# A change to a kernel

A Trainium2 kernel in raw Bass. Each change is traced through the code before it is run; then its result is given, and at the end why.

## The inputs

From the reference program:

~~~python
D_MODEL = 2048
BATCH = 1
SEQ = 1024
DEPTH = 1
MIX_WIDTH = D_MODEL
HEAD_DIM = 64
BLOCK = 128
ROPE_THETA = 10000.0
EPS = 1e-6
NEG_INF = -1e30
A_WIDTH = MIX_WIDTH // 2
A_VDIM = 2 * HEAD_DIM
A_HEADS = A_WIDTH // A_VDIM
A_SUB = HEAD_DIM
B_WIDTH = MIX_WIDTH - A_WIDTH
B_HEADS = B_WIDTH // HEAD_DIM
B_KV_HEADS = B_HEADS // 8
B_GROUP = B_HEADS // B_KV_HEADS
WINDOW = 128
SPLIT_SIZES = (
    A_HEADS * 2 * A_SUB,
    A_HEADS * 2 * A_SUB,
    A_WIDTH,
    A_WIDTH,
    B_HEADS * HEAD_DIM,
    B_KV_HEADS * HEAD_DIM,
    B_KV_HEADS * HEAD_DIM,
    B_WIDTH,
)
PROJ_WIDTH = sum(SPLIT_SIZES)
SPLIT_IDX = tuple(int(i) for i in np.cumsum(SPLIT_SIZES)[:-1])
kernel_name = "hymba_diffattn_swa_sinks_layer"
_drawn_inputs = setup_inputs
def setup_inputs(seed: int = 0) -> dict:
    key = jax.random.key(seed)
    ks = jax.random.split(key, 16)
    f32 = jnp.float32
    x = jax.random.normal(ks[0], (BATCH, SEQ, D_MODEL), f32)
    positions = jnp.broadcast_to(jnp.arange(SEQ, dtype=jnp.int32), (BATCH, SEQ))
    gain = lambda k, shape: 1.0 + 0.05 * jax.random.normal(k, shape, f32)
    return {
        "x": x,
        "positions": positions,
        "norm_w": gain(ks[1], (DEPTH, D_MODEL)),
        "w_in": jax.random.normal(ks[2], (DEPTH, D_MODEL, PROJ_WIDTH), f32) * D_MODEL ** -0.5,
        "q_norm_a": gain(ks[3], (DEPTH, A_SUB)),
        "k_norm_a": gain(ks[4], (DEPTH, A_SUB)),
        "lambda_q1": 0.1 * jax.random.normal(ks[5], (DEPTH, A_SUB), f32),
        "lambda_k1": 0.1 * jax.random.normal(ks[6], (DEPTH, A_SUB), f32),
        "lambda_q2": 0.1 * jax.random.normal(ks[7], (DEPTH, A_SUB), f32),
        "lambda_k2": 0.1 * jax.random.normal(ks[8], (DEPTH, A_SUB), f32),
        "subln_w": gain(ks[9], (DEPTH, A_VDIM)),
        "q_norm_b": gain(ks[10], (DEPTH, HEAD_DIM)),
        "k_norm_b": gain(ks[11], (DEPTH, HEAD_DIM)),
        "sinks": 0.5 * jax.random.normal(ks[12], (DEPTH, B_HEADS), f32),
        "w_out": jax.random.normal(ks[13], (DEPTH, MIX_WIDTH, D_MODEL), f32) * MIX_WIDTH ** -0.5,
    }
def setup_inputs(seed=0):
    import zlib
    import numpy as np
    out = dict(_drawn_inputs(seed))
    spreads = {}
    factors = {'q_norm_a': 2.742,
     'k_norm_a': 3.454,
     'lambda_q1': 200.0,
     'lambda_q2': 2.994,
     'lambda_k2': 4.603,
     'subln_w': 3.179,
     'q_norm_b': 8.0,
     'k_norm_b': 8.0,
     'sinks': 200.0}
    for name, (base, spread) in spreads.items():
        noise = np.random.default_rng([zlib.crc32(name.encode()), seed]).standard_normal(out[name].shape)
        drawn = base * np.exp(spread * noise) if base else spread * noise
        out[name] = __import__('jax').numpy.asarray(drawn.astype(out[name].dtype))
    for name, factor in factors.items():
        out[name] = (out[name] * factor).astype(out[name].dtype)
    return out
~~~

## The kernel

This version passes the check below. Parts that the changes do not touch are left out, as marked.

~~~python
import math
from contextlib import ExitStack
import concourse.bass as bass
import numpy as np
from concourse import mybir
F32 = mybir.dt.float32
F32R = mybir.dt.float32r
I32 = mybir.dt.int32
ALU = mybir.AluOpType
ACT = mybir.ActivationFunctionType
AX = mybir.AxisListType.X
P = 128
D = 2048
S = 1024
HD = 64
HALF = HD // 2
NR = S // P
KT = D // P
AH = 8
BC = 4
# ... lines 21 to 29 left out
NQ_IN = 4 * (2 + 4 * (AH + BC))
N_AT_A = [1, 1, 1, 1, 2, 2, 2, 2]
KINDS = "A" * AH + "B" * BC
PHASES = [(0, 1), (1, 6), (7, 1), (8, 1), (9, 1), (10, 1), (11, 1), (12, 1)]
SP_PHASES = [(0, 1), (1, 5), (6, 1), (7, 1), (8, 1), (9, 1), (10, 1), (11, 1), (12, 1)]
HALF_K = KT // 2
LEFTS = ["S3", "A12", "S2", "S1", "S4", "A22"]
LEFT_AT = {"A11": (0, 0), "S3": (0, 512), "A12": (HALF_K, 0), "S2": (HALF_K, 512), "S1": (0, 0), "S4": (HALF_K, 0), "A22": (0, 512)}
# ... lines 38 to 40 left out
OUT_TILES = [(g, kk) for g in range(len(GROUPS)) for kk in range(HALF_K)]
STORED = [g for g, (x, n) in enumerate(GROUPS) if x in OUT_OF]
NQ_OUT = NQ_IN + 8
RING_LOADS = {3: (4, 5), 6: (6, 7)}
RING_SPLITS = {0: (3,), 6: (4, 5), 8: (6, 7), 14: (8, 9)}
# ... lines 46 to 56 left out
def sum_steps(first, s):
    if first == AH:
        return [("S3", s // 2, s % 2)]
    if first < len(KINDS) and first > AH:
        kk, m = 2 * (first - AH - 1) + (s > 9), s - (11 if s > 9 else 4)
        return [("S", kk, m)] if m in (0, 2, 3, 4, 5) else []
    return []
def split_at(j):
    return [(x, j - f) for x, f in SPLIT_AT.items() if 0 <= j - f < HALF_K]
def left_seq(x, kk):
    return LOADED_LEFT.index(x) * 4 + kk // 2
def kind(it):
    return KINDS[it] if 0 <= it < len(KINDS) else None
def proj_kind(it):
    return "O" if it == len(KINDS) else kind(it)
def tile_desc(c, p):
    k, c = c
    if k == "O":
        return dict(kind=k, p=p, T=26 + 2 * BC + p, GT=0, norm=False, turned=False)
    if k == "A":
        return dict(unit=c, p=p, kind=k, T=c * 3 + (2 + min(p, 3)), K=c * 2 + (1 + p), GT=c, w=p,
                    norm=p < 2, turned=p < 3)
    return dict(unit=c, p=p, kind=k, T=c * 2 + (26 - 2 * AH + min(p, 2)), K=c * 2 + (17 - 2 * AH + p),
                GT=c * 2 + (8 - 2 * AH + max(p - 2, 0)), w=2, norm=p < 2, turned=p < 2)
KV_TILES = [dict(kind="kv", p=0, T=0, K=0, GT=0, w=3, norm=True, turned=False),
            dict(kind="kv", p=1, T=1, K=1, GT=0, w=3, norm=False, turned=False)]
# ... lines 83 to 88 left out
def uses_of(first_it):
# ... lines 90 to 92 left out
    for s in range(16):
        i = s // 2
        turned = []
        if s % 4 < 2 and s >= 4:
            p = s // 4 - 1
            if proj and tile_desc((proj, 0), p)["turned"]:
                turned.append(("PT", p, s % 2))
        if s % 2 == 0:
            out += turned
            k, j = (cur, i - 1) if i >= 1 else (prev, NR - 1)
            if k:
                out += [("AT", j, m) for m in range(2 if k == "B" else N_AT_A[j])]
        else:
# ... lines 106 to 109 left out
            if i + 1 < NR and cur or i + 1 == NR and nxt:
                out.append(("T", (i + 1) % NR))
# ... lines 112 to 115 left out
    for it in range(-1, 13):
# ... lines 117 to 120 left out
def use_number(name, it, first_it):
    return BASE[first_it] + uses_of(first_it).index(name) + (it - first_it) * len(uses_of(first_it))
def bank_of(name, first_it):
    return (BASE[first_it] + uses_of(first_it).index(name)) % 2
def qk_split(i, it, first):
    if i:
        return use_number(("T", i), it, first) + 1
# ... lines 128 to 148 left out
def decoder_layer(nc, x, positions, norm_w, w_in, q_norm_a, k_norm_a, lambda_q1, lambda_k1,
# ... lines 150 to 163 left out
    with ExitStack() as ctx:
        def sb(name, shape, dt=F32):
            return ctx.enter_context(nc.sbuf_tensor(name, shape, dt))
        def sem(name):
            return ctx.enter_context(nc.semaphore(name))
        hT_hi = sb("hT_hi", [P, KT, S], F32R)
        hT_lo = sb("hT_lo", [P, KT, S], F32R)
        w_raw = sb("w_raw_sb", [P, 2, 512])
        w_hi = sb("w_hi_sb", [P, 4, 512], F32R)
        w_lo = sb("w_lo_sb", [P, 4, 512], F32R)
# ... lines 174 to 190 left out
        with nc.sbuf_tensor("w_kv_hi", [P, 4, 512], F32R) as w_kv_hi:
            pass
        tbuf = sb("w_out_sums", [P, 4, 512])
# ... lines 194 to 218 left out
        ps_a = ctx.enter_context(nc.psum_tensor("ps_a", [P, 4, 512], F32))
        ps_b = ctx.enter_context(nc.psum_tensor("ps_b", [P, 4, 512], F32))
        p_proj = [ps_a[:, 0, :], ps_a[:, 1, :]]
        p_s = ps_a[:, 2:4, :]
        p_tr = [ps_b[:, 0, :], ps_b[:, 1, :]]
        p_o = ps_b[:, 2, :]
        p_tmp = ps_b[:, 3, :]
        half_rows = [slice(0, HD), slice(HD, P)]
        def kv_sums(b):
            return ps_a[:, 2 * b:2 * b + 2, :].rearrange("p a (r c) -> p (a r) c", r=2)
        kv_raw = [a.rearrange("p a b -> p (a b)") for a in (w_raw[:, :, :], gate_y[:, :, :])]
        kv_raw += [stage_rows[:, 0:1024], stage_rows[:, 1024:2048]]
        def kv_part(Q):
            return kv_raw[Q // 2][:, (Q % 2) * 512:(Q % 2) * 512 + 512]
        def kv_weights(a, a_kv, Q):
            return a[:, Q, :] if Q < 4 else a_kv[:, Q - 4, :]
        names = """consts k_zeros ident_ready par_in lam_in lam_sum lam_exp pos_in ang rope_arg rope_ready
            x_sq x_pow x_scaled x_hi norm_in ones_ready norm_spread norm_copied kv_summed kv_read kv_lo_pool
            w_hi_ready w_lo_ready w_used
            tp_done tp_free sq_ready ss_ready norm_chain rs_ready
# ... lines 239 to 244 left out
        sm = {n: sem("s_" + n) for n in names}
# ... lines 246 to 270 left out
        def proj_tile(it, first, s):
            nxt = proj_kind(first + 1)
            if not nxt:
                return None, None, tile_desc(("O", 0), 3)
            p = s // 4
            d = tile_desc((nxt, it + 1), p)
            u = (it + 1) * 4 + (2 + p)
            if p:
                before = tile_desc((nxt, it + 1), p - 1)
            elif first == -1:
                before = KV_TILES[1]
            else:
                before = tile_desc((kind(first), it), 3)
            return d, u, before
        def y_time(first, s):
# ... lines 286 to 291 stand in the diff
        def norm_block_back(it, first, s, back):
            tb = turned_before(it, first, s - back) if s >= back else None
            return tb if tb and tb[0]["norm"] and tb[2] == 1 else None
        def turned_before(it, first, s):
            d, u, before = proj_tile(it, first, s)
            if s % 4 > 1 or not before["turned"] or d is None and s > 1:
                return None
            name = ("PT", "before", s) if s < 2 else ("PT", s // 4 - 1, s % 2)
            return before, name, s % 2
        @block.sync
        def _(sp):
            def load_x(r):
                wait(sp, sm["tp_done"], 4 * (r - 2))
                sp.dma_start(x_raw[r % 3], x2[r * P:(r + 1) * P, :]).then_inc(x_in[r % 3], 16)
# ... lines 306 to 315 left out
            def load_ring(R):
                Q, n, kk = NQ_IN + R, R // 4, R % 4
                wait(sp, sm["w_lo_ready"], Q - 1)
                sp.dma_start(w_raw[:, Q % 2, :], w_out[0, kk * P:(kk + 1) * P, n * 512:(n + 1) * 512])\
                  .then_inc(w_in_sem[Q % 2], 16)
            def load_held(n):
                if n:
                    sp.wait_ge(sm["p1_summed"], 2)
                else:
                    sp.wait_ge(sm["w_used"], NQ_IN)
                    sp.wait_ge(sm["w_copied"], 16 * AH)
                for c in range(2):
                    r, k = (4 + 2 * c) * P, KT - 4 + 2 * c
                    src = scr_w[r - 512:r - 512 + 2 * P, n * 512:(n + 1) * 512].rearrange("(k p) t -> p k t", p=P)
                    sp.dma_start(hT_lo[:, k:k + 2, 512:1024].bitcast(F32), src).then_inc(p1w_in[c], 16)
            def load_w_out(j):
# ... lines 332 to 334 left out
                (x, n), Q = GROUPS[g], NQ_OUT + j
                r = slice(kk * P, (kk + 1) * P)
# ... lines 337 to 343 left out
                wait(sp, sm["w_lo_ready"], Q - 1)
                sp.dma_start(w_raw[:, Q % 2, :], src).then_inc(w_in_sem[Q % 2], 16)
# ... lines 346 to 349 left out
            def load_left(x, pair):
                lo, hi = 2 * pair, 2 * pair + 2
                if x == "S3":
                    sp.wait_ge(sm["s3_stored"], 16 * HALF_K)
                elif x in STORED_SUM:
                    sp.wait_ge(sm["s_stored"], 16 * hi)
                else:
                    y_stored(hi - 1 + (0 if x == "A11" else HALF_K))
                if x in ("S1", "S4", "A22"):
                    sp.wait_ge(sm["w_used"], NQ_OUT + HALF_K * {"S1": 0, "A22": 2, "S4": 4}[x])
                else:
                    sp.wait_ge(sm["w_used"], NQ_IN - 4 + (LEFT_AT[x][0] + hi - 1) // 4 + 1)
# ... lines 362 to 369 left out
                sp.dma_start(hT_lo[:, k + lo:k + hi, t:t + 512].bitcast(F32), src.rearrange("(k p) t -> p k t", p=P))\
# ... lines 371 to 383 left out
            def load_rows(kk, b):
                sp.wait_ge(sm["s3_stored"], 16 * HALF_K)
                wait(sp, sm["s_stored"], 16 * kk)
                y_stored(HALF_K + kk)
# ... lines 388 to 410 left out
            def load_ahead(it, first, s):
                if first == len(KINDS) - 1:
                    if s in HELD_LOADS:
                        load_held(HELD_LOADS[s])
                    for R in RING_LOADS.get(s, ()):
                        load_ring(R)
# ... lines 417 to 431 left out
            def store_rows(d, b, n):
                src = rows[:, b, :]
                if d["norm"]:
                    wait(sp, rst_ready[b], d["K"] + 1)
# ... lines 436 to 438 left out
                elif d["kind"] == "O":
                    wait(sp, pp_copied[b], d["T"] + 1)
# ... lines 441 to 444 left out
                else:
                    wait(sp, sm["tp_free"], n + 1)
                t, p = slice(b * 512, (b + 1) * 512), d["p"]
                c = slice(p * P, (p + 1) * P)
                if d["kind"] == "A":
                    dst = scr_a[bass.ds(d["unit"], 1), t, c].rearrange("a (r t) c -> t (a r) c", r=4)
                elif d["kind"] == "B":
# ... lines 452 to 459 left out
            def load_step(nk, unit, i):
# ... lines 461 to 469 left out
                t = slice(i * P, (i + 1) * P)
# ... lines 471 to 488 left out
            def load_gate(st):
                i, unit = st["i"], st["unit"]
                t = slice(i * P, (i + 1) * P)
# ... lines 492 to 503 left out
            def store_y(st, it, first):
                i = st["i"]
                t = slice(i * P, (i + 1) * P)
                if st["k"] == "A":
                    wait(sp, sm["tp_free"], use_number(("YT", i), it, first) + 1)
# ... lines 509 to 546 left out
            def body(it, first):
                for s in range(16):
# ... lines 549 to 555 left out
                    if first == len(KINDS) and s == 1:
# ... lines 557 to 566 left out
                    if s % 2 == 0:
                        if cur and i + 1 < NR and not (first == len(KINDS) - 1 and i):
# ... lines 569 to 571 left out
                        if back2 and back2["k"] == "B" and not (first == len(KINDS) and s == 2):
# ... lines 573 to 577 left out
                    if first == len(KINDS) - 1 and s % 2 and i + 2 < NR:
# ... lines 579 to 583 left out
                    if tb and not norm_block_back(it, first, s, 0):
                        store_rows(tb[0], tb[2], use_number(tb[1], it, first))
# ... lines 586 to 609 left out
                    if s == 0 and AH < first <= len(KINDS):
                        if first == AH + 1:
                            store_s3(HALF_K - 1)
                        else:
                            store_s(2 * (first - AH - 1) - 1)
                    if first == len(KINDS) and s == 1:
                        load_left("A12", 3)
                    if first == len(KINDS) and s == 2:
# ... lines 618 to 622 left out
                        sp.wait_ge(sm["o_read"], 2 * NR * len(KINDS))
                    if first == len(KINDS) and s == 3:
                        sp.wait_ge(sm["tp_done"], use_number(("AT", NR - 1, 1), it, first) + 1)
# ... lines 626 to 662 left out
            e = len(STORED) - 1
            for r in range(4):
                sp.wait_ge(sm["out_ready"], 4 * (len(GROUPS) - 3) + r + 1)
                sp.dma_start(part(out2, e)[:, r], x_buf[e % 2][:, r * 512:(r + 1) * 512]).then_inc(out_st[e % 2], 16)
            for b in range(2):
                sp.wait_ge(out_st[b], 32 * (len(STORED) // 2) + (32 if b else 0))
                sp.wait_ge(gstored[b], 16 * (AH + 2 * BC))
                sp.wait_ge(ystored[b], 8 * NR * (AH + 2 * BC))
        @block.scalar
        def _(act):
            def split_w(Q, b4, w=512):
                wait(act, w_in_sem[b4 % 2], (Q - b4) * 8 + (16 * (b4 // 2 + 1) - 64))
                wait(act, sm["w_used"], Q - 7 if isinstance(Q, int) and Q < 12 else Q - 3)
                act.activation(w_hi[:, b4, 0:w], w_raw[:, b4 % 2, 0:w], ACT.Copy).then_inc(sm["w_hi_ready"], 1)
            def split_kv(Q):
                act.wait_ge(w_kv_in[Q // 2], 16)
                act.activation(kv_weights(w_hi, w_kv_hi, Q), kv_part(Q), ACT.Copy).then_inc(sm["w_hi_ready"], 1)
            def square_x(r):
                act.wait_ge(x_in[r % 3], 16 * (r // 3 + 1))
                act.activation(hT_lo[:, :, r * P:(r + 1) * P], x_raw[r % 3].rearrange("p (k t) -> p k t", k=KT),
                               ACT.Square, accum_out=ss_x[:, r:r + 1]).then_inc(sm["x_sq"], 1)
            def kv_out(b):
                wait(act, sm["w_used" if b else "kv_summed"], 8 if b else 1)
                if b:
                    wait(act, sm["ss_ready"], b)
                act.activation(gate_y[:, 0, :].rearrange("p (r c) -> p r c", r=4), kv_sums(b)[:, :, 0:P], ACT.Square)\
                   .then_inc(sm["sq_ready"], 1)
                act.activation(stage[:, b, :].rearrange("p (r c) -> p r c", r=4), kv_sums(b)[:, :, P:2 * P], ACT.Copy)\
                   .then_inc(pp_copied[b], 2)
            act.dma_start(tbuf[0:1, :, :].rearrange("p a t -> p (a t)"), norm_w[0:1, :]).then_inc(sm["norm_in"], 16)
# ... lines 693 to 699 stand in the diff
                    act.wait_ge(sm["tp_done"], 4 * r + g + 1)
                    act.activation(hT_hi[:, 4 * g:4 * g + 4, r * P:(r + 1) * P],
                                   ps_b[:, g, :].rearrange("p (k t) -> p k t", k=4), ACT.Copy)\
                       .then_inc(sm["x_hi"], 1)
                if r + 2 < NR:
                    square_x(r + 2)
                if r == 6:
                    act.wait_ge(sm["rope_arg"], 2)
                    act.activation(cos_t[:, :, :], cos_t[:, :, :], ACT.Sin).then_inc(sm["rope_ready"], 1)
                    act.activation(sin_t[:, :, :], sin_t[:, :, :], ACT.Sin).then_inc(sm["rope_ready"], 1)
            kv_out(0)
            act.wait_ge(sm["lam_sum"], 1)
            act.activation(neg_lam[:, 2:4], neg_lam[:, 0:2], ACT.Exp).then_inc(sm["lam_exp"], 1)
            for Q in range(8, 10):
                split_w(Q, Q % 4)
            kv_out(1)
            def stage_free(before, b, it, first):
                if before is KV_TILES[1]:
                    wait(act, stored[b], 32)
                elif before["kind"] == "O":
                    wait(act, stored[b], (before["T"] + 1) * 16)
                elif before["turned"]:
                    n = use_number(("PT", before["p"], b), it, first)
                    wait(act, sm["tp_free"], n + 1)
# ... lines 724 to 743 left out
            def held_high(g):
                act.wait_ge(p1w_in[g % 4 // 2], 16 * (g // 4 + 1))
                act.activation(held(hT_hi, g), held(hT_lo, g).bitcast(F32), ACT.Copy).then_inc(sm["p1w_hi"], 1)
            def square_heads(d, n, bank, b):
                wait(act, sm["tp_done"], n + 1)
                wait(act, sm["norm_chain"], d["K"] * 6 + 3 * b)
                act.activation(p_tmp, p_tr[bank], ACT.Square).then_inc(sm["sq_ready"], 1)
# ... lines 751 to 753 left out
            def body(it, first):
                Q0 = (it + 1) * 16 + 8
                for s in range(16):
                    i = s // 2
                    d, u, before = proj_tile(it, first, s)
                    last = first == len(KINDS) - 1
                    if last:
                        for R in RING_SPLITS.get(s, ()):
                            split_w(NQ_IN + R, R % 4)
                        for g in HELD_SPLITS.get(s, ()):
                            held_high(g)
                    elif d:
                        split_w(Q0 + (s + 2), (s + 2) % 4)
                    t = y_time(first, s)
                    a11_high(*{14: (0, 1), 16: (4, 5), 18: (6, 7)}.get(t, ()))
                    for k in S3_HIGHS.get(s, ()) if last else ():
                        high_of("S3", k)
                    if d:
                        if s % 4 == 3 and not last:
                            evacuate(d, before, u, it, first)
                    elif s < 4:
                        for j in range(4 * s + 2, 4 * s + 6):
                            if j == 8:
                                second_b(step_at(i - 1, it, first))
                            split_w(NQ_OUT + j, j % 4)
# ... lines 779 to 785 left out
                    if tb and tb[0]["norm"]:
                        square_heads(tb[0], use_number(tb[1], it, first), bank_of(tb[1], first), tb[2])
                    if s % 2 == 0:
# ... lines 789 to 792 left out
                        if back1:
                            wait(act, sm["pv_done"], back1["G"])
                            for m, (lo, hi) in enumerate(at_spans(back1)):
                                name = ("AT", back1["i"], m)
                                wait(act, sm["tp_done"], use_number(name, it, first) + 1)
                                act.activation(aT_hi[:, lo:hi], p_tr[bank_of(name, first)][:, 0:hi - lo],
                                               ACT.Copy).then_inc(sm["at_hi"], 1)
                        for g in HELD_SPLITS_LATE.get(s, ()) if last else ():
                            held_high(g)
                        if s == 14 and last:
                            evacuate(d, before, u, it, first)
                        if cur and cur["k"] == "A":
                            exp_a(cur, 0)
                        elif cur and (not last or s == 14):
                            exp_b(cur, it - AH)
                    else:
                        if cur and cur["k"] == "A":
                            exp_a(cur, 1)
                        if back1 and back1["k"] == "A":
                            wait(act, sm["pv_done"], back1["G"] + 1)
                            act.activation(o_sb[:, P:2 * P], p_o[:, P:2 * P], ACT.Copy).then_inc(sm["o_second"], 1)
                        elif back1 and d and not last:
                            second_b(back1)
                        nk = cur["k"] if cur and i + 1 < NR else kind(first + 1) if i + 1 == NR else None
# ... lines 817 to 823 stand in the diff
                            hi_v(cur, it)
                        if last and s % 4 == 3 and s < 15:
                            evacuate(d, before, u, it, first)
                        if last and s < 15:
                            exp_b(cur, it - AH)
                        if back1 and last:
                            second_b(back1)
                        if back1 and back1["k"] == "A":
                            wait(act, sm["o_read"], back1["G"] * 2 + 2)
                            act.activation(p_o[:, 2 * P:3 * P], o_sb[:, 0:P], ACT.Square,
                                           scale=inv_sum[:, back1["i"] % 2, 0:1], accum_out=ss_o[:, 2:3])\
                               .then_inc(sm["o_squared"], 1)
                        if cur:
                            if not last or s == 15:
                                hi_v(cur, it)
                        if t == 15:
                            split_w(NQ_IN + 2, 2)
                            a11_high(2, 3)
            def high_of(x, k):
                act.wait_ge(left_in[left_seq(x, k)], 16)
                act.activation(operand(hT_hi, x, k), operand(hT_lo, x, k).bitcast(F32), ACT.Copy)\
# ... lines 845 to 848 left out
            def out_work(j):
                for x, kk in split_at(j):
                    high_of(x, kk)
                for g in range(2):
                    r = j - (8 * (g + 1) + 3)
                    if 0 <= r < 4:
                        act.wait_ge(sm["w_used"], NQ_OUT + HALF_K * (g + 1))
                        act.wait_ge(sm["o_read"], 2 * NR * len(KINDS))
                        act.activation(z_sum[g][:, r, :], (ps_a, ps_b)[g][:, r, :], ACT.Copy).then_inc(sm["p7_copied"], 1)
            def hi_qk(nk, j, bank, unit):
                w = P if nk == "A" else 2 * P
                for c, h in enumerate(half_rows):
                    ins = act.activation(q_pair[h, c * w:(c + 1) * w], bank[h, 0:w], ACT.Copy, scale=QSCALE)
# ... lines 862 to 865 left out
                t = slice(j * P, (j + 1) * P)
                if nk == "A":
                    for c, h in enumerate(half_rows):
                        for dst in half_rows:
                            ins = act.activation(k_dup[c][dst, t], bank[h, w:w + P], ACT.Copy)
                else:
                    ins = act.activation(k_dup[0][:, t], bank[:, w:w + P], ACT.Copy)
# ... lines 873 to 904 left out
            for j in range(18, len(OUT_TILES)):
                split_w(NQ_OUT + j, j % 4)
                out_work(j)
        @block.tensor
        def _(pe):
            def three(dst, a_hi, a_lo, b_hi, b_lo, start, stop):
                pe.matmul(dst, a_hi, b_hi, start=start, stop=False)
                pe.matmul(dst, a_hi, b_lo, start=False, stop=False)
                return pe.matmul(dst, a_lo, b_hi, start=False, stop=stop)
            def bank_free(n):
                wait(pe, sm["tp_free"], n - 1)
            def quarter(d, u, q, b, before):
# ... lines 917 to 919 left out
                if q == 0 and before is not None:
# ... lines 921 to 923 left out
                    elif before["turned"] or before["kind"] == "O":
                        wait(pe, pp_copied[b], before["T"] + 1)
                    else:
                        wait(pe, pp_gated[b], before["GT"] + 1)
                if part_o:
                    n, second = d["p"] // 2, d["p"] % 2
                    t = slice((2 * second + b) * P, (2 * second + b + 1) * P)
                    for kk in (2 * q, 2 * q + 1):
                        if kk < 4:
                            b_hi, b_lo = w_hi[:, kk, :], w_lo[:, kk, :]
                            if b == 0 and not second:
                                pe.wait_ge(sm["w_lo_ready"], NQ_IN + 4 * n + kk + 1)
                        else:
                            b_hi, b_lo = held(hT_hi, kk), held(hT_lo, kk)
# ... lines 938 to 941 left out
                        mm = three(p_proj[b], operand(hT_hi, "A11", kk)[:, t], operand(hT_lo, "A11", kk)[:, t], b_hi, b_lo,
                                   kk == 0, kk == HALF_K - 1)
# ... lines 944 to 948 left out
                for k in range(4):
                    w, kk = slice(k * P, (k + 1) * P), 4 * q + k
                    t = slice(b * 512, (b + 1) * 512)
                    mm = three(p_proj[b], w_hi[:, q, w], w_lo[:, q, w], hT_hi[:, kk, t], hT_lo[:, kk, t],
# ... lines 953 to 957 left out
            def turn_tile(d, b, n, bank):
                wait(pe, pp_copied[b], d["T"] + 1)
                bank_free(n)
                for r in range(4):
                    mm = pe.transpose(p_tr[bank][:, r * P:(r + 1) * P], stage[:, b, r * P:(r + 1) * P], ident[:, :])
# ... lines 963 to 966 left out
            def scores_a(st, c, it, first):
                i = st["i"]
                w = (i + 1) * P
                if c == 0:
                    wait(pe, sm["tp_free"], qk_split(i, it, first))
                wait(pe, sm["x_done"], st["G"] * 2 + c)
                flat = p_s.rearrange("p a b -> p (a b)")
                for lo in range(0, w, 512):
                    t = slice(lo, min(w, lo + 512))
                    mm = q_times_k(flat[:, t], q_pair[:, c * P:(c + 1) * P], k_dup[c][:, t], kT_lo[c][:, t])
                mm.then_inc(sm["s_done"], 1)
            def scores_b(st, it, first):
                i = st["i"]
                wait(pe, sm["tp_free"], qk_split(i, it, first))
                wait(pe, sm["x_done"], st["G"] * 2)
                t = slice(max(i - 1, 0) * P, (i + 1) * P)
                lo = P if i == 0 else 0
                last = first == len(KINDS) - 1
                if last:
                    pe.wait_ge(sm["mask_high"], 1)
                for r in range(2):
                    if last:
                        pe.matmul(p_s[:, r, :], ident_r, mask_r, start=True, stop=False)
                    for p in range(2):
                        mm = q_times_k(p_s[:, r, p * 256 + lo:p * 256 + 256],
                                       q_pair[:, (2 * r + p) * P:(2 * r + p + 1) * P], k_dup[0][:, t], kT_lo[0][:, t],
                                       not last, not last or p == 1)
                    mm.then_inc(sm["s_done"], 1)
            def turn_probs(st, it, first):
# ... lines 996 to 1003 left out
                for m, (lo, hi) in enumerate(at_spans(st)):
                    name = ("AT", i, m)
                    bank_free(use_number(name, it, first))
                    for b in range((hi - lo) // P):
                        mm = pe.transpose(p_tr[bank_of(name, first)][:, b * P:(b + 1) * P],
                                          blocks[lo // P + b], ident[:, :])
                    mm.then_inc(sm["tp_done"], 1)
            def values(st, it, first):
                i = st["i"]
                last = ("AT", i, len(at_spans(st)) - 1)
                wait(pe, sm["v_split"], v_count(st["k"], st["unit"], i))
                wait(pe, sm["tp_free"], use_number(last, it, first) + 1)
                wait(pe, sm["o_read"], st["G"] * 2)
                if st["k"] == "A":
                    for b in range(i + 1):
                        a = slice(b * P, (b + 1) * P)
# ... lines 1020 to 1025 left out
                                  for a in (aT_hi, aT_lo))
                    dst = p_o.rearrange("d (n t) -> d n t", n=4)
                    for b in range(nb):
                        vb = i - (nb - 1) + b
                        pe.matmul(dst, v_hi[:, vb, :], a_hi[:, b], start=b == 0, stop=False)
                        mm = pe.matmul(dst, v_hi[:, vb, :], a_lo[:, b], start=False, stop=b == nb - 1)
                mm.then_inc(sm["pv_done"], 1)
            def turn_o(st, it, first):
                name = ("YT", st["i"])
                wait(pe, sm["o_ready"], st["G"] + 1)
                bank_free(use_number(name, it, first))
                pe.transpose(p_tr[bank_of(name, first)][:, 0:P], o_sb[:, 0:P], ident[:, :])\
                  .then_inc(sm["tp_done"], 1)
            def turn_qk(nk, i, it, first):
# ... lines 1040 to 1047 stand in the diff
            def out_bank_free(g):
                if g == 1:
                    pe.wait_ge(sm["tp_free"], BASE[12] + len(uses_of(12)))
                    pe.wait_ge(sm["o_read"], 2 * NR * len(KINDS))
                elif g < 4:
                    pe.wait_ge(sm["p7_copied"], 4 * (g - 1))
                else:
                    pe.wait_ge(sm["out_ready"], 4 * (g - 3))
            def left_ready(j):
                g, kk = OUT_TILES[j]
# ... lines 1058 to 1069 stand in the diff
                pe.wait_ge(sm["w_lo_ready"], NQ_OUT + j + 1)
                left_ready(j)
                for r in range(4):
                    mm = out_rows(j, r)
                mm.then_inc(sm["w_used"], 1)
            def first_tiles():
                for j in range(2):
                    pe.wait_ge(sm["w_lo_ready"], NQ_OUT + j + 1)
                    left_ready(j)
                    for r in range(2):
                        pe.wait_ge(pp_copied[r], tile_desc(("O", 0), 3)["T"] + 1)
                        out_rows(j, r)
                for r in (2, 3):
                    pe.wait_ge(sm["x_done"], 2 * NR * len(KINDS) - 1 + (r - 2))
                    for j in range(2):
                        mm = out_rows(j, r)
                mm.then_inc(sm["w_used"], 2)
            def body(it, first):
                for s in range(16):
# ... lines 1089 to 1113 left out
                    if s % 2 == 0:
                        if tb:
                            turn_tile(tb[0], tb[2], use_number(tb[1], it, first), bank_of(tb[1], first))
                    elif back2 and back2["k"] == "A":
                        turn_o(back2, it, first)
                    last = first == len(KINDS) - 1
                    if last and s % 2 and i + 1 < NR:
# ... lines 1121 to 1131 left out
                    if tb:
                        turn_tile(tb[0], tb[2], use_number(tb[1], it, first), bank_of(tb[1], first))
# ... lines 1134 to 1138 left out
                    if nk and not last:
                        turn_qk(nk, (i + 1) % NR, it, first)
            def turn_x(r):
                for g in range(4):
                    n = 4 * r + g
                    pe.wait_ge(sm["x_scaled"], n + 1)
                    wait(pe, sm["tp_free"], n - 3)
                    for k in range(4):
                        f = (4 * g + k) * P
                        mm = pe.transpose(ps_b[:, g, k * P:(k + 1) * P], x_raw[r % 3][:, f:f + P], ident[:, :])
                    mm.then_inc(sm["tp_done"], 1)
            def kv_rows(r, half):
                dst = ps_a[:, r // 2, (r % 2) * 256:(r % 2) * 256 + 256]
                t = slice(r * P, (r + 1) * P)
                for kk in range(half * HALF_K, (half + 1) * HALF_K):
                    Q, c = kk // 2, slice(kk % 2 * 256, kk % 2 * 256 + 256)
                    if kk % 4 == 0:
                        pe.wait_ge(sm["tp_free"], 4 * r + kk // 4 + 1)
                    if r == 0 and Q % 2:
                        pe.wait_ge(sm["kv_lo_pool"], Q // 2 + 1)
                    elif r == 0:
                        pe.wait_ge(sm["w_lo_ready"], Q + 2)
                    mm = three(dst, hT_hi[:, kk, t], hT_lo[:, kk, t], kv_weights(w_hi, w_kv_hi, Q)[:, c],
                               kv_weights(w_lo, w_kv_lo, Q)[:, c], kk == 0, kk == KT - 1)
# ... lines 1163 to 1168 left out
            for g in range(4):
                pe.matmul(ps_a[:, g, :], o_sb[0:1, 0:P], tbuf[0:1, g, :], start=True, stop=True).then_inc(sm["norm_spread"], 1)
# ... lines 1171 to 1180 left out
            last = range(len(OUT_TILES) - 4, len(OUT_TILES))
            for j in range(16, last[0]):
                out_tile(j)
            for r in range(4):
                for j in last:
# ... lines 1186 to 1188 left out
                    mm = out_rows(j, r)
                mm.then_inc(sm["row_summed"], 1)
        @block.vector
        def _(dve):
# ... lines 1193 to 1199 left out
            def split_w(Q, b4, w=512):
                wait(dve, sm["w_hi_ready"], Q + 1)
                tt(w_lo[:, b4, 0:w], w_raw[:, b4 % 2, 0:w], w_hi[:, b4, 0:w].bitcast(F32), ALU.subtract)\
                    .then_inc(sm["w_lo_ready"], 1)
            def split_kv(Q):
                dve.wait_ge(sm["w_hi_ready"], Q + 1)
                tt(kv_weights(w_lo, w_kv_lo, Q), kv_part(Q), kv_weights(w_hi, w_kv_hi, Q).bitcast(F32), ALU.subtract)\
                    .then_inc(sm["w_lo_ready"], 2)
            def copy_norm(g):
                dve.wait_ge(sm["norm_spread"], g + 1)
                dve.tensor_copy(norm_rows[:, g * 512:(g + 1) * 512], ps_a[:, g, :]).then_inc(sm["norm_copied"], 1)
            def scale_x(r):
                dve.wait_ge(sm["x_pow"], 3 * (r + 1))
                for g in range(4):
# ... lines 1214 to 1217 left out
                    c = slice(g * 512, (g + 1) * 512)
                    dve.scalar_tensor_tensor(x_raw[r % 3][:, c], x_raw[r % 3][:, c], ss_x[:, r:r + 1], norm_rows[:, c],
                                             ALU.mult, ALU.mult).then_inc(sm["x_scaled"], 1)
            def x_low(r, g):
                n = 4 * r + g
                dve.wait_ge(sm["x_hi"], n + 1)
                dst = (slice(None), slice(4 * g, 4 * g + 4), slice(r * P, (r + 1) * P))
                tt(hT_lo[dst], ps_b[:, g, :].rearrange("p (k t) -> p k t", k=4), hT_hi[dst].bitcast(F32), ALU.subtract)\
                    .then_inc(sm["tp_free"], 1)
# ... lines 1227 to 1294 left out
            for Q in range(8, 10):
                split_w(Q, Q % 4)
# ... lines 1297 to 1300 left out
            def a11_low(*ks):
                for k in ks:
                    low_of("A11", k)
# ... lines 1304 to 1311 left out
            def low_of(x, kk):
                dve.wait_ge(sm[x.lower() + "_hi"], kk + 1)
                lo = operand(hT_lo, x, kk)
                tt(lo, lo.bitcast(F32), operand(hT_hi, x, kk).bitcast(F32), ALU.subtract)\
# ... lines 1316 to 1327 left out
            def sum_group(g, r):
# ... lines 1329 to 1331 left out
                else:
                    dve.wait_ge(sm["w_used"], NQ_OUT + HALF_K * (g + 1))
# ... lines 1334 to 1336 left out
                ps = (ps_a, ps_b)[g % 2][:, r, :]
# ... lines 1338 to 1369 left out
            def rows_out(d, b, n, bank):
                dst = rows[:, b, :]
                wait(dve, stored[b], d["T"] * 16)
                if not d["norm"]:
                    wait(dve, sm["tp_done"], n + 1)
                    dve.tensor_copy(dst, p_tr[bank]).then_inc(sm["tp_free"], 1)
                    return
                seq = d["K"] * 2 + b
                wait(dve, sm["sq_ready"], seq + 1)
                wait(dve, sm["rs_ready"], seq * 3)
                dve.tensor_reduce(ss_h[:, 0:8], p_tmp.rearrange("p (g c) -> p g c", g=8), AX, ALU.add)\
                   .then_inc(sm["ss_ready"], 1)
                x3 = dst.rearrange("p (g c) -> p g c", g=8)
                tt(x3, p_tr[bank].rearrange("p (g c) -> p g c", g=8),
                   head_w[:, d["w"], :].unsqueeze(1).to_broadcast([P, 8, HD]), ALU.mult)\
                    .then_inc(sm["tp_free"], 1)
            def rotate(d, b, n):
                if not d["norm"]:
                    return
                seq = d["K"] * 2 + b
                dst = rows[:, b, :]
                x5 = dst.rearrange("p (r h f c) -> p r h f c", r=4, h=2, f=2)
                tmp = gate_y[:, 1, :] if d is KV_TILES[0] else p_tmp
                t5 = tmp.rearrange("p (r h f c) -> p r h f c", r=4, h=2, f=2)
                r4 = slice(4 * b, 4 * b + 4)
                sn = sin_t[:, r4, :].unsqueeze(2).to_broadcast([P, 4, 2, HALF])
                cs = cos_t[:, r4, :].unsqueeze(2).to_broadcast([P, 4, 4, HALF])
                if d is KV_TILES[0]:
                    wait(dve, sm["kv_read"], b + 1)
                    wait(dve, sm["norm_chain"], 3 * b)
                else:
                    wait(dve, sm["tp_free"], n + 1)
                wait(dve, sm["ss_ready"], seq + 1)
                tt(t5[:, :, :, 0, :], x5[:, :, :, 1, :], sn, ALU.mult)
                tt(t5[:, :, :, 1, :], x5[:, :, :, 0, :], sn, ALU.mult).then_inc(sm["norm_chain"], 1)
                x4 = dst.rearrange("p (r g c) -> p r g c", r=4, g=4)
                wait(dve, sm["norm_chain"], seq * 3 + 1)
                tt(x4, x4, cs, ALU.mult).then_inc(sm["norm_chain"], 1)
                wait(dve, sm["norm_chain"], seq * 3 + 2)
                tt(x5[:, :, :, 0, :], x5[:, :, :, 0, :], t5[:, :, :, 0, :], ALU.subtract)
                tt(x5[:, :, :, 1, :], x5[:, :, :, 1, :], t5[:, :, :, 1, :], ALU.add)\
                    .then_inc(sm["norm_chain"], 1)
            def max_a(st, c):
                i = st["i"]
                flat = p_s.rearrange("p a b -> p (a b)")
                last = flat[:, i * P:(i + 1) * P]
                n = st["G"] * 2 + (c + 1)
                wait(dve, sm["s_done"], n)
                tt(last, last, mask[:, P:2 * P], ALU.add).then_inc(sm["masked"], 1)
# ... lines 1419 to 1445 left out
                tt(high, low, sk, ALU.add).then_inc(sm["sink_ready"], 1)
            def held_low(g):
                dve.wait_ge(sm["p1w_hi"], g + 1)
                tt(held(hT_lo, g), held(hT_lo, g).bitcast(F32), held(hT_hi, g).bitcast(F32), ALU.subtract)\
                    .then_inc(sm["p1w_lo"], 1)
            def lo_probs(st, it, first):
                for m, (lo, hi) in enumerate(at_spans(st)):
                    name = ("AT", st["i"], m)
                    if st["k"] == "A":
                        seq = st["unit"] * 12 + sum(N_AT_A[:st["i"]]) + m
                    else:
                        seq = (st["unit"] - AH) * 16 + (12 * AH + 2 * st["i"] + m)
                    wait(dve, sm["at_hi"], seq + 1)
# ... lines 1459 to 1466 stand in the diff
                t = slice(i * P, (i + 1) * P)
                for c, h in enumerate(half_rows):
                    col = slice(c * w, (c + 1) * w)
                    ins = dve.scalar_tensor_tensor(q_pair[half_rows[1 - c], col], bank[h, 0:w], QSCALE,
                                                   q_pair[h, col].bitcast(F32), ALU.mult, ALU.subtract)
                if not new_kv(nk, unit):
                    ins.then_inc(sm["tp_free"], 1)
                    return
                if nk == "A":
                    for c, h in enumerate(half_rows):
                        ins = tt(kT_lo[c][h, t], bank[h, w:w + P], k_dup[c][h, t].bitcast(F32), ALU.subtract)
                else:
                    ins = tt(kT_lo[0][:, t], bank[:, w:w + P], k_dup[0][:, t].bitcast(F32), ALU.subtract)
                ins.then_inc(sm["tp_free"], 1)
# ... lines 1481 to 1497 left out
            def y_out(st, it, first):
                i = st["i"]
                wait(dve, gate_ld[i % 2], stored_before(st) + (16 if st["k"] == "A" else 32))
                if st["k"] == "A":
                    name, w = ("YT", i), P
                    wait(dve, sm["tp_done"], use_number(name, it, first) + 1)
                    dve.scalar_tensor_tensor(gate_y[:, i % 2, 0:w], p_tr[bank_of(name, first)][:, 0:w], sub_c[:, 1:2],
                                             gate_y[:, i % 2, 0:w], ALU.mult, ALU.mult).then_inc(sm["tp_free"], 1)
# ... lines 1506 to 1512 left out
            kv_heads(1)
            dve.wait_ge(sm["rope_ready"], 2)
            for b in range(2):
                rotate(KV_TILES[0], b, None)
            def body(it, first):
                Q0 = (it + 1) * 16 + 8
                for s in range(16):
                    i = s // 2
                    d, u, before = proj_tile(it, first, s)
                    t = y_time(first, s)
                    cur = step_at(i, it, first)
                    back1 = step_at(i - 1, it, first)
                    back2 = step_at(i - 2, it, first)
# ... lines 1526 to 1532 stand in the diff
                    elif d:
                        split_w(Q0 + (s + 2), (s + 2) % 4)
                    elif s < 4:
                        for j in range(4 * s + 2, 4 * s + 6):
                            if j == 8:
# ... lines 1538 to 1544 stand in the diff
                        gate(d, 0)
                        gate(d, 1)
                    if s % 2 and cur and cur["k"] == "B" and not last:
                        sum_b(cur)
                    tb = turned_before(it, first, s)
                    late = norm_block_back(it, first, s, 1)
                    if s % 2 and cur and cur["k"] == "A":
                        max_a(cur, 1)
                    if tb:
                        n = use_number(tb[1], it, first)
                        rows_out(tb[0], tb[2], n, bank_of(tb[1], first))
                    if s % 2 == 0:
                        if cur and cur["k"] == "A":
                            max_a(cur, 0)
                        elif cur:
                            if not last:
                                mask_b(cur)
# ... lines 1562 to 1569 stand in the diff
                            tt(o_sb[:, 0:P], p_o[:, 0:P], o_sb[:, P:2 * P], ALU.add).then_inc(sm["o_read"], 2)
                        if cur and cur["k"] == "A":
                            combine(cur)
                        if back1 and back1["k"] == "B" and d and not last:
                            y_out(back1, it, first)
                        nk = cur["k"] if cur and i + 1 < NR else kind(first + 1) if i + 1 == NR else None
                        if nk:
                            lo_qk(nk, (i + 1) % NR, it, first)
                        if last:
                            sum_b(cur)
                            y_out(back1, it, first)
                        if t == 15:
                            split_w(NQ_IN + 2, 2)
                            a11_low(2, 3)
                    if tb and not norm_block_back(it, first, s, 0):
                        rotate(tb[0], tb[2], n)
                    if late:
                        rotate(late[0], 1, use_number(late[1], it, first))
# ... lines 1588 to 1590 left out
            for j in range(18, len(OUT_TILES)):
                split_w(NQ_OUT + j, j % 4)
# ... lines 1593 to 1598 left out
        def _(pool):
# ... lines 1600 to 1623 left out
            for Q in range(1, 8, 2):
                pool.wait_ge(sm["w_hi_ready"], Q + 1)
                pool.tensor_tensor(kv_weights(w_lo, w_kv_lo, Q), kv_part(Q), kv_weights(w_hi, w_kv_hi, Q).bitcast(F32),
# ... lines 1627 to 1629 left out
            pool.wait_ge(sm["tp_free"], 4 * NR)
# ... lines 1631 to 1633 left out
            def norms(d, b):
                seq = d["K"] * 2 + b
                wait(pool, sm["ss_ready"], seq + 1)
                inv_rms(ss_h[:, 0:8], ss_h[:, 8:16], ss_h[:, 16:24], 2, sm["rs_ready"], seq * 3)
            def scale_rows(d, b):
                if not d["norm"]:
                    return
                seq = d["K"] * 2 + b
                wait(pool, sm["norm_chain"], seq * 3 + 3)
# ... lines 1643 to 1667 left out
            def s3_low(k):
                pool.wait_ge(sm["s3_hi"], k + 1)
                lo = operand(hT_lo, "S3", k)
                pool.tensor_tensor(lo, lo.bitcast(F32), operand(hT_hi, "S3", k).bitcast(F32), ALU.subtract)\
# ... lines 1672 to 1681 left out
            def body(it, first):
                for s in range(16):
# ... lines 1684 to 1686 left out
                    last = first == len(KINDS) - 1
                    if s % 2 and last:
                        lo_v(cur)
                    if s % 2 and cur and cur["k"] == "B":
# ... lines 1691 to 1694 left out
                    if s % 2:
# ... lines 1696 to 1701 left out
                        if cur and not last:
# ... lines 1703 to 1708 left out
                    for k in S3_LOWS.get(s, ()) if first == len(KINDS) - 1 else ():
# ... lines 1710 to 1737 left out
~~~

## The check

Each version is built for the chip and then run in the instruction-level simulator with its race detector on. The run must end, and the outputs must be finite and agree with the reference within bounds. A version can fail by a data race, a semaphore race, a deadlock, NaN or inf, wrong values, a read of memory that it has not written, or a refusal by the build. The simulator fills memory that was never written with NaN and refuses most reads of bytes that still belong to an earlier tile.

## Change 1, to the kernel above

~~~diff
--- before.py
+++ after.py
@@ -286,6 +286,8 @@
             return (first - (len(KINDS) - 2)) * 16 + s
         def held(a, g):
             return a[:, KT - 4 + g % 4, 512:1024]
+        def qk_bank(i, first):
+            return p_tmp if first == len(KINDS) - 1 else p_tr[bank_of(("T", i), first)]
         def operand(a, x, kk):
             k, t = LEFT_AT[x]
             return a[:, k + kk, t:t + 512]
@@ -693,7 +695,7 @@
             square_x(0)
             for r in range(NR):
                 for g in range(4):
-                    for Q in ((0, 1, 2, 3), (4, 5), (6, 7), ())[g] if r == 0 else ():
+                    for Q in ((0, 1, 2, 3, 4, 5), (6, 7), (), ())[g] if r == 0 else ():
                         split_kv(Q)
                     if r == 0 and g == 2:
                         square_x(1)
@@ -817,7 +819,7 @@
                         if nk:
                             name = ("T", (i + 1) % NR)
                             n = use_number(name, it, first)
-                            bank = p_tr[bank_of(name, first)]
+                            bank = qk_bank((i + 1) % NR, first)
                             wait(act, sm["tp_done"], n + 1)
                             hi_qk(nk, (i + 1) % NR, bank, it if i + 1 < NR else it + 1)
                         if last and s < 15:
@@ -1040,8 +1042,14 @@
                 name = ("T", i)
                 wait(pe, loaded[i % 2], loads_by(nk, it + 1 if i == 0 else it, i))
                 n = use_number(name, it, first)
-                bank_free(n)
-                bank = p_tr[bank_of(name, first)]
+                bank = qk_bank(i, first)
+                if first == len(KINDS) - 1:
+                    if i == 1:
+                        pe.wait_ge(sm["norm_chain"], 6 * tile_desc(("B", first), 1)["K"] + 6)
+                    else:
+                        pe.wait_ge(sm["tp_free"], use_number(("T", i - 1), it, first) + 1)
+                else:
+                    bank_free(n)
                 for a in range(3 if nk == "B" and new_kv(nk, it + 1 if i == 0 else it) else 2):
                     mm = pe.transpose(bank[:, a * P:(a + 1) * P], qkv[:, i % 2, a * P:(a + 1) * P], ident[:, :])
                 mm.then_inc(sm["tp_done"], 1)
@@ -1058,12 +1066,12 @@
                 x, n = GROUPS[g]
                 if n == 0:
                     pe.wait_ge(sm[x.lower() + "_lo"], kk + 1)
-            def out_rows(j, r):
+            def out_rows(j, r, c=slice(0, 512)):
                 g, kk = OUT_TILES[j]
                 t = slice(r * P, (r + 1) * P)
                 x = GROUPS[g][0]
-                return three((ps_a, ps_b)[g % 2][:, r, :], operand(hT_hi, x, kk)[:, t], operand(hT_lo, x, kk)[:, t],
-                             w_hi[:, j % 4, :], w_lo[:, j % 4, :], kk == 0, kk == HALF_K - 1)
+                return three((ps_a, ps_b)[g % 2][:, r, c], operand(hT_hi, x, kk)[:, t], operand(hT_lo, x, kk)[:, t],
+                             w_hi[:, j % 4, c], w_lo[:, j % 4, c], kk == 0, kk == HALF_K - 1)
             def out_tile(j):
                 if j and j % HALF_K == 0:
                     out_bank_free(j // HALF_K)
@@ -1459,8 +1467,7 @@
                     tt(aT_lo[:, lo:hi], p_tr[bank_of(name, first)][:, 0:hi - lo], aT_hi[:, lo:hi].bitcast(F32),
                        ALU.subtract).then_inc(sm["tp_free"], 1)
             def lo_qk(nk, i, it, first):
-                name = ("T", i)
-                bank = p_tr[bank_of(name, first)]
+                bank = qk_bank(i, first)
                 w = P if nk == "A" else 2 * P
                 unit = it + 1 if i == 0 else it
                 wait(dve, sm["t_hi"], (unit * NR + i) * 2 + 2)
@@ -1526,7 +1533,7 @@
                     to_gate = s % 2 and back2 and back2["k"] == "A"
                     last = first == len(KINDS) - 1
                     if last:
-                        for R in RING_SPLITS.get(s, ()):
+                        for R in RING_SPLITS.get(s, ()) if s in (0, 8) else ():
                             split_w(NQ_IN + R, R % 4)
                         for g in HELD_SPLITS.get(s, ()):
                             held_low(g)
@@ -1538,7 +1545,7 @@
                                 y_out(back1, it, first)
                             split_w(NQ_OUT + j, j % 4)
                             out_work(j)
-                    a11_low(*{14: (0, 1), 16: (4, 5), 18: (6, 7)}.get(t, ()))
+                    a11_low(*{14: (0, 1), 18: (6, 7)}.get(t, ()))
                     if to_gate:
                         y_out(back2, it, first)
                     if d and s % 4 == 3 and d["kind"] != "O" and not d["turned"]:
@@ -1562,8 +1569,12 @@
                             max_b(cur, it - AH, not last)
                         if back1:
                             lo_probs(back1, it, first)
+                        if t == 16:
+                            a11_low(4, 5)
                         for g in HELD_SPLITS_LATE.get(s, ()) if last else ():
                             held_low(g)
+                        for R in RING_SPLITS.get(s, ()) if last and s in (6, 14) else ():
+                            split_w(NQ_IN + R, R % 4)
                     else:
                         if back1 and back1["k"] == "A":
                             wait(dve, sm["o_second"], back1["G"] + 1)
~~~

### Trace

1. The diff, in order.
 - `qk_bank(i, first)` is added. It gives `p_tmp` (`ps_b[:, 3, :]`) when `first == 11`, otherwise the old `p_tr` bank.
 - ACT prologue: at r = 0 the `split_kv` schedule becomes Q 0..5 at g = 0 and Q 6, 7 at g = 1. It touches `w_hi`, `w_kv_hi`, `kv_raw`, `w_kv_in`, `w_hi_ready`.
 - ACT body: the bank handed to `hi_qk` comes from `qk_bank`.
 - PE `turn_qk`: bank from `qk_bank`; in the last body `bank_free(n)` is replaced by a `norm_chain` wait (i = 1) or a `tp_free` wait.
 - PE `out_rows`: a column slice `c`, default 0:512.
 - DVE `lo_qk`: bank from `qk_bank`.
 - DVE body: `RING_SPLITS` for s = 6 and 14, and `a11_low(4, 5)` at t = 16, move later in the same step.

2. `qk_bank`, who else uses `p_tmp` at first = 11? `square_heads`, `rows_out` and `rotate` use it for a normed, turned tile. In body 11 the next kind is "O", and an O tile has `norm=False, turned=False`. For s < 2 `before` is B tile p = 3, where `turned=p < 2` is false. So `turned_before` gives nothing for body 11, and its `norm_block_back` is empty too. The last normed tile is unit 11, p = 1, turned at s = 8 and 9 of body 10.

3. Is the handover ordered? For that tile K = 11*2 + (17 - 16 + 1) = 24. `rotate` with b = 1 has seq = 49 and leaves `norm_chain` at 49*3 + 3 = 150. The new PE wait is `6 * tile_desc(("B", first), 1)["K"] + 6` = 6*24 + 6 = 150. That final increment sits on the DVE add that reads `t5`, after the waits for the earlier chain steps. The first transpose into `p_tmp` therefore follows the last DVE read of it.

4. Between successive T uses: T(2) waits `tp_free` >= `use_number(("T", 1)) + 1`. The increment for T(1) comes from the last DVE instruction of `lo_qk`, which itself waits `t_hi`, so ACT's reads in `hi_qk` precede it. i = 7 has the same form. T(0) of unit 11 is made in body 10 at s = 15 with first = 10, and PE, ACT and DVE all then choose `p_tr`. The width is at most 3*128 = 384 fp32, within one 512-fp32 bank. Bank 3 differs from `p_o` (bank 2) and both `p_tr` banks. The other uses keep their numbers, and their `bank_free(n)` still waits for use n - 2. Closed.

5. `out_rows` with the default c: `[:, r, 0:512]` and `w_hi[:, j % 4, 0:512]` are the former operands. The printed calls pass only `(j, r)`. Closed.

6. Moved DVE splits. At s = 6 the pair R = 4, 5 now follows `max_b` and `lo_probs`. Could PE need those weights before DVE gets there? The O-tile wait `NQ_IN + 4 * n + kk + 1` is taken with `b == 0 and not second`. For s = 4..7, p = 1, which is `second`, so no such wait arises; R = 4, 5 are first wanted for p = 2, at s >= 8. PE can thus give DVE the AT transposes of s = 6. SP's ring load R = 6 waits `w_lo_ready` Q - 1, which becomes later but is reached without that load. At s = 14, R = 8 and 9 are the first output tiles, used in the next body. The order R = 3, 4, 5, 6, 7, 8, 9 on `w_lo_ready` is kept. No cycle shows in the printed lines.

7. `a11_low(4, 5)`: `y_time` gives t = 16 for first = 11, s = 0, an even step, so the moved call is reached. ACT issues `a11_high(4, 5)` before its `at_hi` copies, so the preceding `lo_probs` can finish. `a11_low(6, 7)` at t = 18 still comes after. Closed.

8. The prologue split. `kv_weights(a, a_kv, Q)` returns `a[:, Q, :] if Q < 4 else a_kv[:, Q - 4, :]`, so Q = 4 and 5 write `w_kv_hi[:, 0, :]` and `w_kv_hi[:, 1, :]`. What memory is that? `with nc.sbuf_tensor("w_kv_hi", [P, 4, 512], F32R) as w_kv_hi: pass` releases the tensor at once, and the next line allocates `tbuf = sb("w_out_sums", [P, 4, 512])`, the same 8 KiB per partition. `w_kv_hi` and `tbuf` lie on the same bytes.

9. What lives in `tbuf` then? ACT issues `act.dma_start(tbuf[0:1, :, :]..., norm_w[0:1, :])`, incrementing `norm_in`. PE reads it in `pe.matmul(ps_a[:, g, :], o_sb[0:1, 0:P], tbuf[0:1, g, :], ...)` for g = 0..3, incrementing `norm_spread`. So partition 0 of slots 0 and 1 must stay norm_w until PE matmuls g = 0 and 1 are done.

10. Old order on ACT for r = 0: g = 0 split Q 0..3, all into `w_hi`; then `act.wait_ge(sm["tp_done"], 4 * r + g + 1)`, that is tp_done >= 1. Only at g = 1 did Q = 4 write `w_kv_hi`. The increment to 1 comes from `turn_x(0)`, g = 0, which waits `x_scaled`; DVE's scaling uses `norm_rows`, filled by `copy_norm` after `norm_spread`. The PE transposes also follow the norm matmuls in program order, and the Trainium skill states that PE matmuls complete in program order. So tp_done >= 1 protected the `tbuf` reads.

11. New order: `act.dma_start(tbuf...)`, `square_x(0)`, then at g = 0 Q = 0, 1, 2, 3, 4, 5, and only afterwards the wait for tp_done >= 1. What stands before Q = 4? `square_x(0)` waits `x_in[0]` >= 16, and `split_kv` waits `w_kv_in[Q // 2]` >= 16, here `w_kv_in[2]`. These are DMA completions for x and the kv weights. Neither `norm_in` nor `norm_spread` is waited on by ACT, and an engine that issues a DMA does not thereby wait for its data; the Trainium skill says the completion semaphore is the ordering available.

12. Could the load behind `w_kv_in[2]` carry the order? Its issuing lines are left out. Its destination is `stage_rows[:, 0:1024]`, unrelated to `tbuf`, so nothing printed ties it to PE's norm matmuls. On the printed lines, ACT's write of `w_kv_hi[:, 0, :]` on partition 0 is unordered with the norm_w DMA write and with PE's read of `tbuf[0:1, 0, :]`; Q = 5 repeats this for slot 1.

13. The rest of that hunk: `w_hi_ready` still rises in order Q = 0..7, so the `Q + 1` waits of DVE and Pool keep their meaning. Q = 6, 7 at g = 1 come after tp_done >= 1 and are protected. ACT reaches tp_done later but waits on nothing that needs it, so no deadlock is visible.

14. Weighing: the `p_tmp` move and the delayed splits close (steps 3, 4, 6, 7). The early Q = 4 and 5 splits lose the only printed order between ACT's overwrite and PE's read of norm_w in the shared bytes. Corrupt norm rows could follow, but the missing order is what the race detector meets first, in the prologue. The remaining doubt is a hidden wait before the `w_kv_in[2]` load. The forecast is a data race on `tbuf` / `w_kv_hi`.

Verdict before the run: it fails with a data race (chance of passing: 14 in 100).

### Result

The version failed with a data race.

~~~text
RaceCondition: Single-core race (core 0)
WRITE(w_kv_hi) without proper synchronization with prior op READ(w_out_sums) which is PE instruction #1, but this WRITE is only synchronized with PE instructions through #0.
Prior Instruction I-4791 :  PE Matmult wait:S[s_norm_in]>=16 out=[dt.float32@ps_a_set:[[2048, 128], [1, 512]]] in=[dt.float32@w_out_sums_set:[[2048, 1], [1, 512]], dt.float32@o_sb_set:[[256, 1], [1, 128]]] start_tensor_calc=True stop_tensor_calc=True tile_size=(32, 128) tile_position=(0, 0)  update:S[s_norm_spread]++1
Current Instruction I-2148 : ACT Activation wait:S[s_w_kv_in2]>=16 out=[dt.float32r@w_kv_hi_set:[[2048, 128], [1, 512]]] in=[dt.float32@stage_rows_set:[[2048, 128], [1, 512]], 0, 1, 0] func=ActivationFunctionType.Copy  update:S[s_w_hi_ready]++1
~~~

## Trying a fix

Steps 8 to 11 found this fault. ACT's write of `w_kv_hi` slot 0, waiting only for `s_w_kv_in2` >= 16, is Q = 4; PE #1, waiting `s_norm_in` >= 16, is the g = 0 norm matmul reading `w_out_sums`. The repair restores `tp_done` >= 1 before Q = 4, covering Q = 5 too.

~~~diff
--- before.py
+++ after.py
@@ -678,4 +678,6 @@
                 act.activation(w_hi[:, b4, 0:w], w_raw[:, b4 % 2, 0:w], ACT.Copy).then_inc(sm["w_hi_ready"], 1)
             def split_kv(Q):
+                if Q == 4:
+                    act.wait_ge(sm["tp_done"], 1)
                 act.wait_ge(w_kv_in[Q // 2], 16)
                 act.activation(kv_weights(w_hi, w_kv_hi, Q), kv_part(Q), ACT.Copy).then_inc(sm["w_hi_ready"], 1)
~~~

The first transpose group follows all four norm matmuls on PE, so `tp_done` >= 1 orders the reads of `tbuf`, and behind them the norm_w load, before Q = 4 to 7. The wait needs none of those splits: before the change ACT also passed it ahead of Q = 4. Q = 4 and 5 still precede the first `x_hi` copy. The main risk is a fault hidden in the `p_tmp` move or the delayed low splits. Chance of passing: 86 in 100.

The patched version passed the check.

The pass confirms that tp_done >= 1 orders the reported write after its read; the patched version was not run on a chip. The patch cures the fault but adds more order than needed: Q = 4 and 5 also wait for `x_scaled` and four transposes. It gives up their overlap with those and keeps their place before the first `x_hi` copy. Waiting for `norm_spread` in `split_kv` would be narrower. That `turn_x(0)` follows the norm matmuls rests on left-out lines.

## Why change 1 failed

The rule comes from the Trainium skill's architecture overview: the engines run independently, and unsynchronised access to the same memory is a real hazard. Before the change, ACT passed tp_done >= 1 ahead of Q = 4. That first transpose group needs `x_scaled`, hence the first columns of `norm_rows`, hence the g = 0 norm matmul, and it follows the other three in PE's order. A chip could be harmed too, since early ACT writes would replace norm_w before PE reads it; not run.

The trace in hindsight. Steps 8 to 11 decided it, and they hold. The message settles step 12's doubt: even with the `w_kv_in[2]` wait, the write lacks order behind the matmul. Step 12's race at Q = 5, and the one with the norm_w DMA write, are not named by the message; the patched version's wait orders both, as PE's matmul itself waits `norm_in`. Step 10 rested on left-out call sites for `turn_x` and `copy_norm`. Steps 2 to 7 agree with the patched version's pass in the simulator: it keeps the `p_tmp` move, the `out_rows` slice and the delayed splits, though no run tested any of them alone.

To carry over. When writes are moved ahead of a semaphore wait, check whether the destination shares bytes with a buffer under another name, and whether the skipped wait was what ordered that buffer's last read or write.
